# A change to a kernel

A Trainium2 kernel in Tile. Each change is traced through the code before it is run; then its result is given, and at the end why.

## The inputs

From the reference program:

~~~python
D_MODEL = 1024
BATCH = 1
SEQ = 256
DEPTH = 1
DEC_BATCH = 1
DEC_SEQ = 2048
PAST_LEN = 128
GLA_HEADS = 4
GLA_WIDTH = D_MODEL // 2
GLA_DV = GLA_WIDTH // GLA_HEADS
GLA_DK = GLA_DV // 2
GLA_KWIDTH = GLA_HEADS * GLA_DK
GLA_GATE_RANK = 16
GLA_GATE_TAU = 16.0
GLA_CHUNK = 64
SGU_HEADS = 4
SGU_WIDTH = D_MODEL // 4
SGU_HEAD_DIM = SGU_WIDTH // SGU_HEADS
SGU_CHUNK = 128
POOL_WINDOWS = (2, 4, 8, 16)
POOL_GROUPS = len(POOL_WINDOWS)
POOL_WIDTH = D_MODEL // 4
POOL_GROUP_DIM = POOL_WIDTH // POOL_GROUPS
MIX_WIDTH = GLA_WIDTH + SGU_WIDTH + POOL_WIDTH
D_FF = ((8 * D_MODEL // 3 + 127) // 128) * 128
EPS = 1e-6
IN_PARTS = (GLA_KWIDTH, GLA_KWIDTH, GLA_WIDTH, GLA_WIDTH, 2 * GLA_GATE_RANK,
            SGU_WIDTH, SGU_WIDTH, POOL_WIDTH)
IN_WIDTH = sum(IN_PARTS)
IN_SPLITS = tuple(int(s) for s in np.cumsum(IN_PARTS)[:-1])
kernel_name = "hybrid_gla_sgu_pool_encoder"
_first_inputs = setup_inputs
_narrow_inputs = setup_inputs
~~~

The reference program's inputs, by name, type and shape:

~~~text
x_prompt: float32 [1, 256, 1024]
x_sample: float32 [1, 2048, 1024]
norm1_g: float32 [1, 1024]
w_in: float32 [1, 1024, 2336]
gla_gate_w2: float32 [1, 2, 16, 256]
gla_gate_b: float32 [1, 2, 256]
gla_norm_g: float32 [1, 512]
sgu_ln_g: float32 [1, 256]
sgu_ln_b: float32 [1, 256]
sgu_w: float32 [1, 4, 128, 128]
sgu_b: float32 [1, 4, 128]
pool_w: float32 [1, 4, 64, 64]
pool_scale: float32 [1, 256]
w_o: float32 [1, 1024, 1024]
norm2_g: float32 [1, 1024]
w_ffn_in: float32 [1, 1024, 5632]
conv_w: float32 [1, 3, 2816]
conv_b: float32 [1, 2816]
w_ffn_out: float32 [1, 2816, 1024]
norm_f: float32 [1024]
~~~

## The kernel

This version passes the check below. Parts that the changes do not touch are left out, as marked.

~~~python
import heapq
from contextlib import ExitStack
import numpy as np
import concourse.bass as bass
import concourse.tile as tile
from concourse import mybir
from concourse._compat import with_exitstack
F32 = mybir.dt.float32
F32R = mybir.dt.float32r
U8 = mybir.dt.uint8
AF = mybir.ActivationFunctionType
ALU = mybir.AluOpType
PSUM = bass.MemoryType.PSUM
DRAM = bass.MemoryType.DRAM
P = 128
D = 1024
KD = D // P
S_SAMPLE = 2048
S_PROMPT = 256
T = S_SAMPLE + S_PROMPT
NT = T // P
DFF = 2816
NJ = DFF // P
EPS = 1e-6
W1C = 1312
W2C = 1024
NRAW = 4
G1 = (0, 512, 896, 1312)
PARTS = (5, 5, 4, 4, 4)
CW = 388
C_ID = 0
C_TF = 128
C_TB = 256
C_MF = 384
C_MB = 512
C_CI = 640
C_IW = 642
C_EL = 644
C_ER = 660
C_N = 676
V_G1 = 0
V_SO = 8
V_G2 = 16
V_NF = 24
V_SB = 32
V_CW = 36
V_CB = V_CW + 3 * NJ
V_N = V_CB + NJ
BLOCKS = [
# ... lines 50 to 53 left out
SUPERS = [(12, 4), (8, 4), (16, 2), (4, 4), (0, 4)]
class Pipe:
    def __init__(self):
        self.pos, self.n, self.heap = 0, 0, []
    def add(self, gen, delay=0):
        self.n += 1
        heapq.heappush(self.heap, (self.pos + delay, self.n, gen))
# ... lines 61 to 67 left out
    def tick(self):
        self.pos += 1
        while self.heap and self.heap[0][0] <= self.pos:
            self.step()
    def flush(self):
        while self.heap:
            self.step()
@with_exitstack
def trunk(ctx: ExitStack, tc: tile.TileContext, xT, wa, wb, gw2, gb, rows, wsT, plw, wo, w1, w2, vec, cst, yT):
    nc = tc.nc
    V, SC, GP, TE, SY = nc.vector, nc.scalar, nc.gpsimd, nc.tensor, nc.sync
    const = ctx.enter_context(tc.tile_pool(name="const", bufs=1))
    rawp = ctx.enter_context(tc.tile_pool(name="rawp", bufs=NRAW, side="right"))
    psp = ctx.enter_context(tc.tile_pool(name="psp", bufs=1, space=PSUM))
    dr = ctx.enter_context(tc.tile_pool(name="dr", bufs=1, space=DRAM))
    ctx.enter_context(tc.manual_schedule(engines={mybir.EngineType.PE}))
    def ps(name):
        return psp.tile([P, 512], F32, tag="ps", name=name, bufs=5)
    def pmt(name):
        return psp.tile([P, 512], F32, tag="pm", name=name, bufs=3)
    def rawt(name):
        return rawp.tile([P, 1024], F32, tag="raw", name=name)
    d_q = [dr.tile([P, 512], F32, name=f"dq{i}") for i in range(NT)]
    d_o = [dr.tile([P, 512], F32, name=f"do{i}") for i in range(NT)]
    d_e = [dr.tile([P, 512], F32, name=f"de{i}") for i in range(NT)]
    d_c = [dr.tile([P, 2, 2, P], F32, name=f"dc{i}") for i in range(NT)]
    d_w = [dr.tile([P, KD, P], F32, name=f"dw{c}") for c in range(KD)]
    d_x = {s: dr.tile([P, KD, n * P], F32, name=f"dx{s}") for s, n in SUPERS}
    cs = const.tile([P, C_N], F32, name="cs")
    vc = const.tile([P, V_N], F32, name="vc")
    ident = cs[:, C_ID:C_ID + P]
    tri = const.tile([P, 2, P], F32R, name="tri")
    msk = const.tile([P, 2, P], U8, name="msk")
    ones = const.tile([P, P], F32, name="ones")
    V.memset(ones, 1.0)
    mhalf = const.tile([P, 8], F32, name="mhalf")
    V.memset(mhalf, -0.5)
    rr = const.tile([P, NT], F32, name="rr")
    rh = const.tile([P, NT], F32, name="rh")
    cc = const.tile([P, NT, 4], F32, name="cc")
    def split(hi, lo, src, scale=None):
        if scale is None:
            SC.activation(hi, src, AF.Copy)
            V.tensor_tensor(out=lo, in0=src, in1=hi.bitcast(F32), op=ALU.subtract)
        else:
            SC.activation(hi, src, AF.Copy, scale=scale)
            V.scalar_tensor_tensor(out=lo, in0=src, scalar=scale, in1=hi.bitcast(F32),
                                   op0=ALU.mult, op1=ALU.subtract)
    def mm3(out, lh, ll, rhs_h, rhs_l, first, last):
        TE.matmul(out, lh, rhs_h, start=first, stop=False)
        TE.matmul(out, lh, rhs_l, start=False, stop=False)
        TE.matmul(out, ll, rhs_h, start=False, stop=last)
    h4 = lambda t_: t_.rearrange("p (h d) -> p h d", h=4)
    v4 = lambda t_: t_.rearrange("p (h e d) -> p h e d", h=4, e=2)
    pipe = Pipe()
    SC.preload_act_table_set("natural_log_exp_and_others")
    pre = {}
    with ExitStack() as st:
        wp = st.enter_context(tc.tile_pool(name="s1w", bufs=1))
        sp = st.enter_context(tc.tile_pool(name="s1", bufs=2))
        wh = [wp.tile([P, 2, W1C], F32R, name=f"wk{k}") for k in range(KD)]
        XW = 16 + P
        PAD = 8
        xs, post = {}, {}
        def load1(i):
            xt = sp.tile([P, KD, P], F32, tag="xt", name="xt")
            SY.dma_start(out=xt, in_=xT[i])
            xs[i] = [xt]
        def prep1(i):
            xt = xs[i][0]
            xh = sp.tile([P, KD, P], F32R, tag="xh", name="xh")
            xl = sp.tile([P, KD, P], F32R, tag="xl", name="xl")
            split(xh, xl, xt)
            sq = sp.tile([P, KD, P], F32, tag="sq", name="sq", bufs=1)
            SC.activation(sq, xt, AF.Square)
            GP.tensor_tensor(out=sq[:, 0:4], in0=sq[:, 0:4], in1=sq[:, 4:8], op=ALU.add)
            GP.tensor_tensor(out=sq[:, 0:2], in0=sq[:, 0:2], in1=sq[:, 2:4], op=ALU.add)
            GP.tensor_tensor(out=sq[:, 0], in0=sq[:, 0], in1=sq[:, 1], op=ALU.add)
            xs[i] = (xh, xl, sq)
# ... lines 147 to 164 left out
        for r in range(3):
            SY.dma_start(out=zr[32 * r:32 * r + 32, 0:512], in_=gw2)
        SY.dma_start(out=zr[96:98, 0:512], in_=gb)
        zw = wp.tile([98, 512], F32R, name="zw")
        SC.activation(zw, zr[:, 0:512], AF.Copy)
        V.tensor_tensor(out=zw[32:64], in0=zr[32:64, 0:512], in1=zw[32:64].bitcast(F32), op=ALU.subtract)
        zl = sp.tile([98, 512], F32R, tag="qd", name="zl")
        V.tensor_tensor(out=zl[96:98], in0=zr[96:98, 0:512], in1=zw[96:98].bitcast(F32), op=ALU.subtract)
        SY.dma_start(out=zw[97:98].bitcast(F32), in_=zl[97:98].bitcast(F32))
        pw = wp.tile([P, 2, P], F32, name="pw")
        SY.dma_start(out=pw, in_=plw)
        NZ = 2
        af = [wp.tile([P, 512], F32, name=f"af{i}") for i in range(NZ)]
        ab = [wp.tile([P, 512], F32, name=f"ab{i}") for i in range(NZ)]
        for t_ in af + ab:
            GP.memset(t_, 0.0)
        lrs = [wp.tile([98, P], F32R, name=f"lrs{i}") for i in range(NZ)]
        for t_ in lrs:
            GP.memset(t_[96:98].bitcast(F32), 1.0)
        def stat1(i):
            pss = ps("pss")
            TE.matmul(pss[:, 0:1], xs[i][2][:, 0], ones[:, 0:1], start=True, stop=True)
            ms = sp.tile([P, 1], F32, tag="ms", name="ms")
            V.tensor_scalar(out=ms, in0=pss[:, 0:1], scalar1=1.0 / D, scalar2=EPS, op0=ALU.mult, op1=ALU.add)
            GP.tensor_tensor(out=rr[:, i:i + 1], in0=ms, in1=mhalf[:, 0:1], op=ALU.pow)
            GP.tensor_scalar(out=rh[:, i:i + 1], in0=rr[:, i:i + 1], scalar1=0.5, scalar2=None, op0=ALU.mult)
        def main1(i):
            xh, xl, _ = xs[i]
            p1 = sp.tile([P, W1C], F32, tag="p1", name="p1")
            pm = [pmt(f"pm{g}") for g in range(3)]
            def mm(k, g):
                c0, c1 = G1[g], G1[g + 1]
                mm3(pm[g][:, 0:c1 - c0], xh[:, k], xl[:, k], wh[k][:, 0, c0:c1], wh[k][:, 1, c0:c1], k == 0, k == KD - 1)
                pipe.tick()
            def evac(g):
                c0, c1 = G1[g], G1[g + 1]
                SC.activation(p1[:, c0:c1], pm[g][:, 0:c1 - c0], AF.Copy, scale=rr[:, i:i + 1])
            if i in (0, NT - 1):
                for k in range(KD):
                    for g in (2, 0, 1):
                        mm(k, g)
                    if k == 4:
                        stat1(i)
                for g in (2, 0, 1):
                    evac(g)
                pipe.add(post1(i, p1), 2)
            else:
                for g in (2, 0, 1):
                    for k in range(KD):
                        mm(k, g)
                        if g == 2 and k == 2:
                            stat1(i)
                    evac(g)
                    if g == 2:
                        pipe.add(post1(i, p1), 3)
            return p1
        state = {}
        def post1(i, p1):
# ... lines 223 to 227 left out
            lr3 = sp.tile([P, 3, 32], F32, tag="lr3", name="lr3", bufs=1)
# ... lines 229 to 236 left out
            xp = sp.tile([P, 2, 2 * PAD + P], F32, tag="xp", name="xp", bufs=3)
# ... lines 238 to 241 left out
            e1 = sp.tile([P, 512], F32, tag="e1", name="e1", bufs=1)
# ... lines 243 to 245 left out
            la = sp.tile([P, 512], F32, tag="la", name="la", bufs=1)
            V.scalar_tensor_tensor(out=la, in0=pz, scalar=0.0, in1=e1, op0=ALU.min, op1=ALU.subtract)
            lah = sp.tile([P, 512], F32R, tag="lah", name="lah", bufs=1)
            lal = sp.tile([P, 512], F32R, tag="lal", name="lal", bufs=1)
# ... lines 250 to 271 left out
            qd = sp.tile([P, 512], F32, tag="qd", name="qd")
            kd = sp.tile([P, 512], F32, tag="kd", name="kd")
            SC.activation(qd, pg, AF.Exp)
            SC.activation(kd, pg, AF.Exp, scale=-1.0)
            ee = sp.tile([P, 4, 2], F32, tag="ee", name="ee")
# ... lines 277 to 290 left out
            qT = sp.tile([P, 512], F32, tag="qT", name="qT")
            kT = sp.tile([P, 512], F32, tag="kT", name="kT", bufs=1)
# ... lines 293 to 299 left out
            if not last_of:
                nx = sp.tile([P, 512], F32, tag="sx", name="sx")
# ... lines 302 to 320 left out
            at = sp.tile([P, 512], F32, tag="at", name="at", bufs=1)
# ... lines 322 to 326 left out
            os_ = sp.tile([P, 512], F32, tag="os", name="os", bufs=1)
            SC.activation(os_, po, AF.Copy)
            GP.dma_start(out=d_o[i], in_=os_)
        def pool_tile(i, xp, first, last):
            W = 2 * PAD + P
            s2 = sp.tile([P, 2, W], F32, tag="s2", name="s2", bufs=1)
            s4 = sp.tile([P, 2, W], F32, tag="s4", name="s4", bufs=1)
            s8 = sp.tile([P, W], F32, tag="s8", name="s8", bufs=1)
            s16 = sp.tile([P, W], F32, tag="s16", name="s16", bufs=1)
# ... lines 336 to 339 left out
            dd = sp.tile([P, 2, P], F32, tag="dd", name="dd", bufs=1)
# ... lines 341 to 350 left out
            co = sp.tile([P, 2, 2, P], F32R, tag="co", name="co", bufs=1)
# ... lines 352 to 366 left out
        for i in range(NT):
# ... lines 368 to 375 left out
                pre[k] = rawt("rawb")
                SY.dma_start(out=pre[k], in_=wb[k])
            main1(i)
            if i == NT - 1:
                pipe.flush()
    with ExitStack() as st:
        wp = st.enter_context(tc.tile_pool(name="s2w", bufs=1, reuse_waits="tile"))
        sp = st.enter_context(tc.tile_pool(name="s2", bufs=2, reuse_waits="tile"))
        wh = [wp.tile([P, 2, W2C], F32R, name=f"vk{k}") for k in range(KD)]
        ws = wp.tile([P, 4, P], F32, name="ws")
        rw = wp.tile([P, 512], F32, name="rw")
        xs, ld = {}, {}
        def load2(i):
            xt = sp.tile([P, KD, P], F32, tag="xt", name="xt2", bufs=1)
            SY.dma_start(out=xt, in_=xT[i])
            first_of, last_of = i in (0, 16), i in (15, 17)
            sl = sp.tile([P, 512], F32, tag="sl", name="sl", bufs=3)
            if last_of:
                GP.memset(sl[64:128], 0.0)
            else:
                SY.dma_start(out=sl[64:128], in_=d_e[i][64:128])
            if first_of:
                GP.memset(sl[0:64], 0.0)
            else:
                SY.dma_start(out=sl[0:64], in_=d_e[i - 1][0:64])
            qT = sp.tile([P, 512], F32, tag="qT", name="qT2")
            SY.dma_start(out=qT, in_=d_q[i])
            oi = sp.tile([P, 512], F32, tag="oi", name="oi")
            SY.dma_start(out=oi, in_=d_o[i])
            xh = sp.tile([P, KD, P], F32R, tag="xh", name="xh2")
            xl = sp.tile([P, KD, P], F32R, tag="xl", name="xl2")
            split(xh, xl, xt)
            if not last_of:
                pv_ = ld[i + 1][0]
                for h in range(4):
                    V.scalar_tensor_tensor(out=sl[64:128, h * P:(h + 1) * P], in0=pv_[64:128, h * P:(h + 1) * P],
                                           scalar=cc[64:128, i, h:h + 1], in1=sl[64:128, h * P:(h + 1) * P],
                                           op0=ALU.mult, op1=ALU.add)
            xs[i] = (xh, xl)
            ld[i] = (sl, qT, oi)
        def gla2(i, box):
            sl, qT, oi = ld[i]
            po = ps("po2")
            for h in range(4):
                TE.matmul(po[:, h * P:(h + 1) * P], qT[:, h * P:(h + 1) * P], sl[:, h * P:(h + 1) * P], start=True, stop=True)
            V.tensor_tensor(out=oi, in0=po, in1=oi, op=ALU.add)
            sq = sp.tile([P, 512], F32, tag="sq", name="sq2", bufs=1)
            SC.activation(sq, oi, AF.Square)
            so = sp.tile([P, 4], F32, tag="so", name="so")
            V.tensor_reduce(out=so, in_=h4(sq), axis=mybir.AxisListType.X, op=ALU.add)
            V.tensor_scalar(out=so, in0=so, scalar1=1.0 / P, scalar2=EPS, op0=ALU.mult, op1=ALU.add)
            GP.tensor_tensor(out=so, in0=so, in1=mhalf[:, 0:4], op=ALU.pow)
            V.tensor_scalar(out=so, in0=so, scalar1=rh[:, i:i + 1], scalar2=None, op0=ALU.mult)
            box["so"] = so
            return
            yield 0
        def sgu2(i, pm, mh, ml, t0):
            uv = sp.tile([P, 512], F32, tag="uv", name="uv")
            SC.activation(uv, pm, AF.Gelu_apprx_tanh, scale=rr[:, i:i + 1])
            bs = sp.tile([P, 8], F32, tag="bs", name="bs")
            V.bn_stats(out=bs[:, 0:6], in_=uv[:, 256:512])
            mv = sp.tile([P, 2], F32, tag="mv", name="mv")
            V.bn_aggr(out=mv, in_=bs[:, 0:6])
            V.tensor_scalar(out=mv[:, 1:2], in0=mv[:, 1:2], scalar1=EPS, scalar2=None, op0=ALU.add)
            GP.tensor_tensor(out=mv[:, 1:2], in0=mv[:, 1:2], in1=mhalf[:, 0:1], op=ALU.pow)
            vn = sp.tile([P, 256], F32, tag="vn", name="vn")
            V.tensor_scalar(out=vn, in0=uv[:, 256:512], scalar1=mv[:, 0:1], scalar2=mv[:, 1:2],
                            op0=ALU.subtract, op1=ALU.mult)
            V.tensor_tensor(out=vn, in0=vn, in1=rw[:, 0:256], op=ALU.mult)
            V.tensor_tensor(out=vn, in0=vn, in1=rw[:, 256:512], op=ALU.add)
            yield 8
            pb = ps("pb")
            for h in range(4):
                TE.matmul(pb[:, h * 64:(h + 1) * 64], ws[:, h], vn[:, h * 64:(h + 1) * 64], start=True, stop=True)
            for h in range(4):
                V.scalar_tensor_tensor(out=uv[:, h * 64:(h + 1) * 64], in0=pb[:, h * 64:(h + 1) * 64],
                                       scalar=vc[:, V_SB + h:V_SB + h + 1], in1=uv[:, h * 64:(h + 1) * 64],
                                       op0=ALU.add, op1=ALU.mult)
            yield 4
            pt = ps("ptu")
            for b in range(2):
                TE.transpose(pt[:, b * P:(b + 1) * P], uv[:, b * P:(b + 1) * P], ident)
            split(mh[:, 4:6, t0:t0 + P], ml[:, 4:6, t0:t0 + P], pt[:, 0:256].rearrange("p (b t) -> p b t", t=P))
        def gate2(i, pm, box, mh, ml, t0):
            oi, so = ld[i][2], box["so"]
            th = sp.tile([P, 512], F32, tag="th", name="th")
            SC.activation(th, pm, AF.Tanh, scale=rh[:, i:i + 1])
            V.scalar_tensor_tensor(out=th, in0=th, scalar=1.0, in1=pm, op0=ALU.add, op1=ALU.mult)
            for h in range(4):
                V.scalar_tensor_tensor(out=th[:, h * P:(h + 1) * P], in0=oi[:, h * P:(h + 1) * P],
                                       scalar=so[:, h:h + 1], in1=th[:, h * P:(h + 1) * P], op0=ALU.mult, op1=ALU.mult)
            yield 6
            pt = ps("ptg")
            for b in range(4):
                TE.transpose(pt[:, b * P:(b + 1) * P], th[:, b * P:(b + 1) * P], ident)
            split(mh[:, 0:4, t0:t0 + P], ml[:, 0:4, t0:t0 + P], pt.rearrange("p (b t) -> p b t", t=P))
        def main2(i, first, mh, ml, t0):
            SY.dma_start(out=mh[:, 6:8, t0:t0 + P].bitcast(F32), in_=d_c[i][:, 0])
            SY.dma_start(out=ml[:, 6:8, t0:t0 + P].bitcast(F32), in_=d_c[i][:, 1])
            xh, xl = xs[i]
            box = {}
            pipe.add(gla2(i, box), 2)
            pm = [pmt(f"qm{g}") for g in range(2)]
            def mm(k, g):
                mm3(pm[g], xh[:, k], xl[:, k], wh[k][:, 0, g * 512:(g + 1) * 512], wh[k][:, 1, g * 512:(g + 1) * 512],
                    k == 0, k == KD - 1)
                pipe.tick()
            if first:
                for k in range(KD):
                    for g in (1, 0):
                        mm(k, g)
                pipe.add(sgu2(i, pm[1], mh, ml, t0))
            else:
                for k in range(KD):
                    mm(k, 1)
                pipe.add(sgu2(i, pm[1], mh, ml, t0))
                for k in range(KD):
                    mm(k, 0)
            pipe.add(gate2(i, pm[0], box, mh, ml, t0))
        def wo_load(c):
            raw = rawt("rawp")
            rv = raw.rearrange("p (k n) -> p k n", k=KD)
            SY.dma_start(out=rv, in_=d_w[c])
            oh = sp.tile([P, KD, P], F32R, tag="oh", name="oh")
            ol = sp.tile([P, KD, P], F32R, tag="ol", name="ol")
            split(oh, ol, rv)
            return oh, ol
        def xr_load(s, m, c):
            xr = sp.tile([P, 4, P], F32, tag="xr", name="xr")
            SY.dma_start(out=xr[:, 0:m], in_=xT[s:s + m, :, c].rearrange("i p t -> p i t"))
            return xr
        def out2(s, m, mh, ml):
            n = m * P
            nxt = wo_load(0), xr_load(s, m, 0)
            for c in range(KD):
                (oh, ol), xr = nxt
                if c + 1 < KD:
                    nxt = wo_load(c + 1), xr_load(s, m, c + 1)
                pw_ = pmt("pw")
                for k in range(KD):
                    mm3(pw_[:, 0:n], oh[:, k], ol[:, k], mh[:, k, 0:n], ml[:, k, 0:n], k == 0, k == KD - 1)
                xf = xr.rearrange("p a t -> p (a t)")[:, 0:n]
                V.tensor_tensor(out=xf, in0=pw_[:, 0:n], in1=xf, op=ALU.add)
                GP.dma_start(out=d_x[s][:, c], in_=xf)
        seq = [(s, m, i) for s, m in SUPERS for i in reversed(range(s, s + m))]
        load2(seq[0][2])
        for k in range(KD):
            if k not in pre:
# ... lines 524 to 528 left out
        due = None
        for n, (s, m, i) in enumerate(seq):
            if i == s + m - 1:
                mh = sp.tile([P, KD, 512], F32R, tag="mh", name="mh", bufs=1)
                ml = sp.tile([P, KD, 512], F32R, tag="ml", name="ml", bufs=1)
            if n + 1 < len(seq):
                load2(seq[n + 1][2])
            main2(i, n == 0, mh, ml, (i - s) * P)
            if due is not None:
                out2(*due)
                due = None
            if i == s:
                due = (s, m, mh, ml)
        pipe.flush()
        out2(*due)
    with ExitStack() as st:
        xp_ = st.enter_context(tc.tile_pool(name="fx", bufs=1, reuse_waits="tile"))
        up_ = st.enter_context(tc.tile_pool(name="fu", bufs=1, reuse_waits="tile"))
        sp = st.enter_context(tc.tile_pool(name="fs", bufs=2, reuse_waits="tile"))
        def rsq(x2, off, n):
            acc = None
            for k in range(KD):
                s = sp.tile([P, CW], F32, tag="tm", name="nsq")
                SC.activation(s[:, 0:n], x2[:, k, off:off + n], AF.Square)
                if acc is None:
                    acc = s
                    s = sp.tile([P, CW], F32, tag="nac", name="nac", bufs=1)
                    first = acc
                    acc = s
                elif first is not None:
                    GP.tensor_tensor(out=acc[:, 0:n], in0=first[:, 0:n], in1=s[:, 0:n], op=ALU.add)
                    first = None
                else:
                    GP.tensor_tensor(out=acc[:, 0:n], in0=acc[:, 0:n], in1=s[:, 0:n], op=ALU.add)
            yield
            starts = list(range(0, n - P + 1, P))
            if n % P:
                starts.append(n - P)
            pn = ps("pn")
            nb = len(starts)
            for b, c0 in enumerate(starts):
                TE.matmul(pn[:, b:b + 1], acc[:, c0:c0 + P], ones[:, 0:1], start=True, stop=True)
            r = sp.tile([P, 4], F32, tag="rt", name="rt")
            V.tensor_scalar(out=r[:, 0:nb], in0=pn[:, 0:nb], scalar1=1.0 / D, scalar2=EPS, op0=ALU.mult, op1=ALU.add)
            GP.tensor_tensor(out=r[:, 0:nb], in0=r[:, 0:nb], in1=mhalf[:, 0:nb], op=ALU.pow)
            dg = sp.tile([P, CW], F32, tag="dg", name="dg", bufs=1)
            for b, c0 in enumerate(starts):
                w = min(P, n - b * P)
                V.tensor_scalar(out=dg[:, b * P:b * P + w], in0=ident[:, P - w:P], scalar1=r[:, b:b + 1], scalar2=None, op0=ALU.mult)
            yield
            pr = ps("pr")
            TE.matmul(pr[:, 0:n], ones, dg[:, 0:n], start=True, stop=True)
            yield pr
        def run(g):
            out = None
            for out in g:
                pass
            return out
        def load_chunk(segs, slot):
            x2 = xp_.tile([P, KD, CW], F32, tag=f"x2{slot}", name="x2", bufs=1)
            col, outs = 0, []
            for (base, S, s0, n) in segs:
                lo, hi = s0 - 1, s0 + n + 1
                if lo < 0:
                    GP.memset(x2[:, :, col:col + 1], 0.0)
                if hi > S:
                    GP.memset(x2[:, :, col + n + 1:col + n + 2], 0.0)
                for s, m in SUPERS:
                    a, e = max(lo, s * P - base, 0), min(hi, (s + m) * P - base, S)
                    if a < e:
                        o = base - s * P
                        SY.dma_start(out=x2[:, :, col + a - lo:col + e - lo], in_=d_x[s][:, :, o + a:o + e])
                outs.append((col + 1, n, base + s0))
                col += n + 2
            return x2, col, outs
        def norm_chunk(x2, ni, slot):
            pr = run(rsq(x2, 0, ni))
            hh = xp_.tile([P, KD, CW], F32R, tag=f"hh{slot}", name="hh", bufs=1)
            hl = xp_.tile([P, KD, CW], F32R, tag=f"hl{slot}", name="hl", bufs=1)
            for k in range(KD):
                tm = sp.tile([P, CW], F32, tag="tm", name="tm")
                V.scalar_tensor_tensor(out=tm[:, 0:ni], in0=x2[:, k, 0:ni], scalar=vc[:, V_G2 + k:V_G2 + k + 1],
                                       in1=pr[:, 0:ni], op0=ALU.mult, op1=ALU.mult)
                split(hh[:, k, 0:ni], hl[:, k, 0:ni], tm[:, 0:ni])
            return hh, hl
        fw = {}
        def prep1_(j):
            out = []
            for e in range(2):
                raw = rawt("rawf")
                rv = raw.rearrange("p (k n) -> p k n", k=KD)
                SY.dma_start(out=rv, in_=w1[j][:, e])
                fh = up_.tile([P, KD, P], F32R, tag="fh", name="fh", bufs=3)
                fl = up_.tile([P, KD, P], F32R, tag="fl", name="fl", bufs=3)
                split(fh, fl, rv)
                out.append((fh, fl))
            fw[j] = out
        def ffn1(j, hs, us):
            (ah, al), (gh, gl) = fw.pop(j)
            out = []
            for (hh, hl, ni) in hs:
                no = ni - 2
                pa = pmt("fa")
                for k in range(KD):
                    mm3(pa[:, 0:ni], ah[:, k], al[:, k], hh[:, k, 0:ni], hl[:, k, 0:ni], k == 0, k == KD - 1)
                pu = ps("fu")
                for k in range(KD):
                    mm3(pu[:, 0:no], gh[:, k], gl[:, k], hh[:, k, 1:1 + no], hl[:, k, 1:1 + no], k == 0, k == KD - 1)
                t0 = sp.tile([P, CW], F32, tag="t0", name="t0")
                cw = lambda e: vc[:, V_CW + e * NJ + j:V_CW + e * NJ + j + 1]
                SC.activation(t0[:, 0:no], pa[:, 1:1 + no], AF.Identity, scale=cw(1), bias=vc[:, V_CB + j:V_CB + j + 1])
                V.scalar_tensor_tensor(out=t0[:, 0:no], in0=pa[:, 0:no], scalar=cw(0), in1=t0[:, 0:no], op0=ALU.mult, op1=ALU.add)
                V.scalar_tensor_tensor(out=t0[:, 0:no], in0=pa[:, 2:2 + no], scalar=cw(2), in1=t0[:, 0:no], op0=ALU.mult, op1=ALU.add)
                SC.activation(t0[:, 0:no], t0[:, 0:no], AF.Silu)
                V.tensor_tensor(out=t0[:, 0:no], in0=t0[:, 0:no], in1=pu[:, 0:no], op=ALU.mult)
                uh = up_.tile([P, CW - 2], F32R, tag="uh", name="uh", bufs=2 * PARTS[0] + 2)
                ul = up_.tile([P, CW - 2], F32R, tag="ul", name="ul", bufs=2 * PARTS[0] + 2)
                split(uh[:, 0:no], ul[:, 0:no], t0[:, 0:no])
                out.append((uh, ul))
            us[j] = out
        gw = {}
        def prep2(j0, n, c):
            raw = rawt("rawg")
            rv = raw.rearrange("p (k n) -> p k n", k=KD)[:, 0:n]
            SY.dma_start(out=rv, in_=w2[c][:, j0:j0 + n])
            gh = up_.tile([P, PARTS[0], P], F32R, tag="gh", name="gh", bufs=2)
            gl = up_.tile([P, PARTS[0], P], F32R, tag="gl", name="gl", bufs=2)
            split(gh[:, 0:n], gl[:, 0:n], rv)
            gw[j0, c] = gh, gl
        def ffn2(j0, n, c, xs, us):
            gh, gl = gw.pop((j0, c))
            for q, (x2, ni, outs) in xs:
                no = ni - 2
                py = pmt("py")
                for k in range(n):
                    uh, ul = us[j0 + k][q]
                    mm3(py[:, 0:no], gh[:, k], gl[:, k], uh[:, 0:no], ul[:, 0:no], k == 0, k == n - 1)
                V.tensor_tensor(out=x2[:, c, 1:1 + no], in0=py[:, 0:no], in1=x2[:, c, 1:1 + no], op=ALU.add)
        def finish(x2, ni, outs):
            no = ni - 2
            pr = run(rsq(x2, 1, no))
            for k in range(KD):
                V.scalar_tensor_tensor(out=x2[:, k, 1:1 + no], in0=x2[:, k, 1:1 + no], scalar=vc[:, V_NF + k:V_NF + k + 1],
                                       in1=pr[:, 0:no], op0=ALU.mult, op1=ALU.mult)
                if k % 4 == 3:
                    for (col, n, t) in outs:
                        SY.dma_start(out=yT[:, k - 3:k + 1, t:t + n], in_=x2[:, k - 3:k + 1, col:col + n])
        starts = [sum(PARTS[:q]) for q in range(len(PARTS))]
        prep1_(0)
        xs = [load_chunk(segs, q) for q, segs in enumerate(BLOCKS[0])]
        hs = [norm_chunk(x2, ni, q) + (ni,) for q, (x2, ni, outs) in enumerate(xs)]
        late = []
        for bi, blk in enumerate(BLOCKS):
            final = bi == len(BLOCKS) - 1
            us = {}
            todo = list(range(NJ))
            if not final:
                nxs = [load_chunk(segs, 2 * ((bi + 1) % 2) + q) for q, segs in enumerate(BLOCKS[bi + 1])]
            for q, n in enumerate(PARTS):
                j0 = starts[q]
                while todo and todo[0] < min(j0 + n + 1, NJ):
                    j = todo.pop(0)
                    if j + 1 < NJ:
                        prep1_(j + 1)
                    elif not final:
                        prep1_(0)
                    ffn1(j, hs, us)
                    if j == 1:
                        for a in late:
                            finish(*a)
                        late = []
                lastq = q == len(PARTS) - 1
                if lastq and not final:
                    hs = [norm_chunk(x2, ni, q_) + (ni,) for q_, (x2, ni, outs) in enumerate(nxs)]
                xe = list(enumerate(xs))
                jobs = [(c, xe) for c in range(KD)]
                if lastq and final:
                    jobs = [(c, [e]) for e in xe for c in range(KD)]
                prep2(j0, n, jobs[0][0])
                for t_, (c, sel) in enumerate(jobs):
                    if t_ + 1 < len(jobs):
                        prep2(j0, n, jobs[t_ + 1][0])
                    ffn2(j0, n, c, sel, us)
                    if lastq and final and c == KD - 1:
                        finish(*sel[0][1])
            if not final:
                late = xs
                xs = nxs
def _consts():
    c = np.zeros((P, C_N), np.float32)
    t = np.arange(P)
    c[:, C_ID:C_ID + P] = np.eye(P)
    s, i = t[:, None], t[None, :]
    c[:, C_TF:C_TF + P] = (1.0 * ((i >= 64) & (s >= 64) & (s <= i)) - 1.0 * ((i < 64) & (s > i) & (s < 64))) / 16.0
    c[:, C_TB:C_TB + P] = (1.0 * ((i < 64) & (s >= i) & (s < 64)) - 1.0 * ((i >= 64) & (s >= 64) & (s < i))) / 16.0
    c[:, C_MF:C_MF + P] = s <= i
    c[:, C_MB:C_MB + P] = s >= i
    c[:, C_CI:C_CI + 2] = (t[:, None] // 64 == np.arange(2)[None]) / 16.0
    win = np.array([[2, 8], [4, 16]])
    for half in range(2):
        rows = slice(64 * half, 64 * half + 64)
        for b in range(2):
            w = int(win[half, b])
            h = w // 2
            c[rows, C_IW + b] = 1.0 / w
            for u in range(8):
                left = min(u, h) + h
                right = h + min(h, 8 - u)
                c[rows, C_EL + 8 * b + u] = w / left
                c[rows, C_ER + 8 * b + u] = w / right
    return c
def kernel(**inputs):
# ... lines 741 to 766 left out
    so = np.concatenate([g["gla_norm_g"][0], np.ones(256, f), g["pool_scale"][0]])
# ... lines 768 to 774 left out
    args = [nc.dram_tensor(f"in_{n}", a.shape, mybir.dt.from_np(a.dtype), kind="ExternalInput").ap() for n, a in arrays.items()]
    y = nc.dram_tensor("out_y", (P, KD, T), F32, kind="ExternalOutput").ap()
# ... lines 777 to 784 left out
~~~

## The check

Each version is built for the chip and then run in the instruction-level simulator with its race detector on. The run must end, and the outputs must be finite and agree with the reference within bounds. A version can fail by a data race, a semaphore race, a deadlock, NaN or inf, wrong values, a read of memory that it has not written, or a refusal by the build. The simulator fills memory that was never written with NaN and refuses most reads of bytes that still belong to an earlier tile. Tile gives a tile its slot at its first write; tiles of one tag take their slots in the order in which the code first writes them, while other ready work may be reordered; a deadlock over slots is found when the kernel is built.

## Change 1, to the kernel above

~~~diff
--- before.py
+++ after.py
@@ -122,21 +122,26 @@
     pipe = Pipe()
     SC.preload_act_table_set("natural_log_exp_and_others")
     pre = {}
-    with ExitStack() as st:
-        wp = st.enter_context(tc.tile_pool(name="s1w", bufs=1))
-        sp = st.enter_context(tc.tile_pool(name="s1", bufs=2))
+    def pool(name, bufs, side=None):
+        return tc.alloc_tile_pool(name=name, bufs=bufs, side=side, reuse_waits="tile")
+    xpool = pool("xpool", 2)
+    if True:
+        w1p = pool("s1w", 1)
+        wp = w1p
+        s1p = pool("s1", 2, "right")
+        sp = s1p
         wh = [wp.tile([P, 2, W1C], F32R, name=f"wk{k}") for k in range(KD)]
         XW = 16 + P
         PAD = 8
         xs, post = {}, {}
         def load1(i):
-            xt = sp.tile([P, KD, P], F32, tag="xt", name="xt")
+            xt = xpool.tile([P, KD, P], F32, tag="xt", name="xt")
             SY.dma_start(out=xt, in_=xT[i])
             xs[i] = [xt]
         def prep1(i):
             xt = xs[i][0]
-            xh = sp.tile([P, KD, P], F32R, tag="xh", name="xh")
-            xl = sp.tile([P, KD, P], F32R, tag="xl", name="xl")
+            xh = xpool.tile([P, KD, P], F32R, tag="xh", name="xh")
+            xl = xpool.tile([P, KD, P], F32R, tag="xl", name="xl")
             split(xh, xl, xt)
             sq = sp.tile([P, KD, P], F32, tag="sq", name="sq", bufs=1)
             SC.activation(sq, xt, AF.Square)
@@ -165,20 +170,20 @@
         for r in range(3):
             SY.dma_start(out=zr[32 * r:32 * r + 32, 0:512], in_=gw2)
         SY.dma_start(out=zr[96:98, 0:512], in_=gb)
-        zw = wp.tile([98, 512], F32R, name="zw")
+        zw = sp.tile([98, 512], F32R, name="zw", bufs=1)
         SC.activation(zw, zr[:, 0:512], AF.Copy)
         V.tensor_tensor(out=zw[32:64], in0=zr[32:64, 0:512], in1=zw[32:64].bitcast(F32), op=ALU.subtract)
         zl = sp.tile([98, 512], F32R, tag="qd", name="zl")
         V.tensor_tensor(out=zl[96:98], in0=zr[96:98, 0:512], in1=zw[96:98].bitcast(F32), op=ALU.subtract)
         SY.dma_start(out=zw[97:98].bitcast(F32), in_=zl[97:98].bitcast(F32))
-        pw = wp.tile([P, 2, P], F32, name="pw")
+        pw = sp.tile([P, 2, P], F32, name="pw", bufs=1)
         SY.dma_start(out=pw, in_=plw)
         NZ = 2
-        af = [wp.tile([P, 512], F32, name=f"af{i}") for i in range(NZ)]
-        ab = [wp.tile([P, 512], F32, name=f"ab{i}") for i in range(NZ)]
+        af = [sp.tile([P, 512], F32, name=f"af{i}", bufs=1) for i in range(NZ)]
+        ab = [sp.tile([P, 512], F32, name=f"ab{i}", bufs=1) for i in range(NZ)]
         for t_ in af + ab:
             GP.memset(t_, 0.0)
-        lrs = [wp.tile([98, P], F32R, name=f"lrs{i}") for i in range(NZ)]
+        lrs = [sp.tile([98, P], F32R, name=f"lrs{i}", bufs=1) for i in range(NZ)]
         for t_ in lrs:
             GP.memset(t_[96:98].bitcast(F32), 1.0)
         def stat1(i):
@@ -376,20 +381,21 @@
                 pre[k] = rawt("rawb")
                 SY.dma_start(out=pre[k], in_=wb[k])
             main1(i)
-            if i == NT - 1:
-                pipe.flush()
-    with ExitStack() as st:
-        wp = st.enter_context(tc.tile_pool(name="s2w", bufs=1, reuse_waits="tile"))
-        sp = st.enter_context(tc.tile_pool(name="s2", bufs=2, reuse_waits="tile"))
+        w1p.release()
+    if True:
+        w2p = pool("s2w", 1)
+        wp = w2p
+        s2p = pool("s2", 2)
+        sp2 = s2p
         wh = [wp.tile([P, 2, W2C], F32R, name=f"vk{k}") for k in range(KD)]
         ws = wp.tile([P, 4, P], F32, name="ws")
         rw = wp.tile([P, 512], F32, name="rw")
         xs, ld = {}, {}
         def load2(i):
-            xt = sp.tile([P, KD, P], F32, tag="xt", name="xt2", bufs=1)
+            xt = xpool.tile([P, KD, P], F32, tag="xt", name="xt2")
             SY.dma_start(out=xt, in_=xT[i])
             first_of, last_of = i in (0, 16), i in (15, 17)
-            sl = sp.tile([P, 512], F32, tag="sl", name="sl", bufs=3)
+            sl = sp2.tile([P, 512], F32, tag="sl", name="sl", bufs=3)
             if last_of:
                 GP.memset(sl[64:128], 0.0)
             else:
@@ -398,12 +404,12 @@
                 GP.memset(sl[0:64], 0.0)
             else:
                 SY.dma_start(out=sl[0:64], in_=d_e[i - 1][0:64])
-            qT = sp.tile([P, 512], F32, tag="qT", name="qT2")
+            qT = sp2.tile([P, 512], F32, tag="qT", name="qT2")
             SY.dma_start(out=qT, in_=d_q[i])
-            oi = sp.tile([P, 512], F32, tag="oi", name="oi")
+            oi = sp2.tile([P, 512], F32, tag="oi", name="oi")
             SY.dma_start(out=oi, in_=d_o[i])
-            xh = sp.tile([P, KD, P], F32R, tag="xh", name="xh2")
-            xl = sp.tile([P, KD, P], F32R, tag="xl", name="xl2")
+            xh = xpool.tile([P, KD, P], F32R, tag="xh", name="xh2")
+            xl = xpool.tile([P, KD, P], F32R, tag="xl", name="xl2")
             split(xh, xl, xt)
             if not last_of:
                 pv_ = ld[i + 1][0]
@@ -419,9 +425,9 @@
             for h in range(4):
                 TE.matmul(po[:, h * P:(h + 1) * P], qT[:, h * P:(h + 1) * P], sl[:, h * P:(h + 1) * P], start=True, stop=True)
             V.tensor_tensor(out=oi, in0=po, in1=oi, op=ALU.add)
-            sq = sp.tile([P, 512], F32, tag="sq", name="sq2", bufs=1)
+            sq = sp2.tile([P, 512], F32, tag="sq", name="sq2", bufs=1)
             SC.activation(sq, oi, AF.Square)
-            so = sp.tile([P, 4], F32, tag="so", name="so")
+            so = sp2.tile([P, 4], F32, tag="so", name="so")
             V.tensor_reduce(out=so, in_=h4(sq), axis=mybir.AxisListType.X, op=ALU.add)
             V.tensor_scalar(out=so, in0=so, scalar1=1.0 / P, scalar2=EPS, op0=ALU.mult, op1=ALU.add)
             GP.tensor_tensor(out=so, in0=so, in1=mhalf[:, 0:4], op=ALU.pow)
@@ -429,16 +435,16 @@
             box["so"] = so
             return
             yield 0
-        def sgu2(i, pm, mh, ml, t0):
-            uv = sp.tile([P, 512], F32, tag="uv", name="uv")
+        def sgu2(i, pm, get, t0, d):
+            uv = sp2.tile([P, 512], F32, tag="uv", name="uv")
             SC.activation(uv, pm, AF.Gelu_apprx_tanh, scale=rr[:, i:i + 1])
-            bs = sp.tile([P, 8], F32, tag="bs", name="bs")
+            bs = sp2.tile([P, 8], F32, tag="bs", name="bs")
             V.bn_stats(out=bs[:, 0:6], in_=uv[:, 256:512])
-            mv = sp.tile([P, 2], F32, tag="mv", name="mv")
+            mv = sp2.tile([P, 2], F32, tag="mv", name="mv")
             V.bn_aggr(out=mv, in_=bs[:, 0:6])
             V.tensor_scalar(out=mv[:, 1:2], in0=mv[:, 1:2], scalar1=EPS, scalar2=None, op0=ALU.add)
             GP.tensor_tensor(out=mv[:, 1:2], in0=mv[:, 1:2], in1=mhalf[:, 0:1], op=ALU.pow)
-            vn = sp.tile([P, 256], F32, tag="vn", name="vn")
+            vn = sp2.tile([P, 256], F32, tag="vn", name="vn")
             V.tensor_scalar(out=vn, in0=uv[:, 256:512], scalar1=mv[:, 0:1], scalar2=mv[:, 1:2],
                             op0=ALU.subtract, op1=ALU.mult)
             V.tensor_tensor(out=vn, in0=vn, in1=rw[:, 0:256], op=ALU.mult)
@@ -451,27 +457,35 @@
                 V.scalar_tensor_tensor(out=uv[:, h * 64:(h + 1) * 64], in0=pb[:, h * 64:(h + 1) * 64],
                                        scalar=vc[:, V_SB + h:V_SB + h + 1], in1=uv[:, h * 64:(h + 1) * 64],
                                        op0=ALU.add, op1=ALU.mult)
-            yield 4
+            yield 4 + d
+            mh, ml = get()
             pt = ps("ptu")
             for b in range(2):
                 TE.transpose(pt[:, b * P:(b + 1) * P], uv[:, b * P:(b + 1) * P], ident)
             split(mh[:, 4:6, t0:t0 + P], ml[:, 4:6, t0:t0 + P], pt[:, 0:256].rearrange("p (b t) -> p b t", t=P))
-        def gate2(i, pm, box, mh, ml, t0):
+        def gate2(i, pm, box, get, t0, d):
             oi, so = ld[i][2], box["so"]
-            th = sp.tile([P, 512], F32, tag="th", name="th")
+            th = sp2.tile([P, 512], F32, tag="th", name="th")
             SC.activation(th, pm, AF.Tanh, scale=rh[:, i:i + 1])
             V.scalar_tensor_tensor(out=th, in0=th, scalar=1.0, in1=pm, op0=ALU.add, op1=ALU.mult)
             for h in range(4):
                 V.scalar_tensor_tensor(out=th[:, h * P:(h + 1) * P], in0=oi[:, h * P:(h + 1) * P],
                                        scalar=so[:, h:h + 1], in1=th[:, h * P:(h + 1) * P], op0=ALU.mult, op1=ALU.mult)
-            yield 6
+            yield 6 + d
+            mh, ml = get()
             pt = ps("ptg")
             for b in range(4):
                 TE.transpose(pt[:, b * P:(b + 1) * P], th[:, b * P:(b + 1) * P], ident)
             split(mh[:, 0:4, t0:t0 + P], ml[:, 0:4, t0:t0 + P], pt.rearrange("p (b t) -> p b t", t=P))
-        def main2(i, first, mh, ml, t0):
+        def pool2(i, get, t0):
+            mh, ml = get()
             SY.dma_start(out=mh[:, 6:8, t0:t0 + P].bitcast(F32), in_=d_c[i][:, 0])
             SY.dma_start(out=ml[:, 6:8, t0:t0 + P].bitcast(F32), in_=d_c[i][:, 1])
+            return
+            yield
+        def main2(i, n, get, t0):
+            d = max(0, 30 - 16 * n)
+            pipe.add(pool2(i, get, t0), 6 + d)
             xh, xl = xs[i]
             box = {}
             pipe.add(gla2(i, box), 2)
@@ -480,31 +494,32 @@
                 mm3(pm[g], xh[:, k], xl[:, k], wh[k][:, 0, g * 512:(g + 1) * 512], wh[k][:, 1, g * 512:(g + 1) * 512],
                     k == 0, k == KD - 1)
                 pipe.tick()
-            if first:
+            if n == 0:
                 for k in range(KD):
                     for g in (1, 0):
                         mm(k, g)
-                pipe.add(sgu2(i, pm[1], mh, ml, t0))
+                pipe.add(sgu2(i, pm[1], get, t0, d))
             else:
                 for k in range(KD):
                     mm(k, 1)
-                pipe.add(sgu2(i, pm[1], mh, ml, t0))
+                pipe.add(sgu2(i, pm[1], get, t0, d))
                 for k in range(KD):
                     mm(k, 0)
-            pipe.add(gate2(i, pm[0], box, mh, ml, t0))
+            pipe.add(gate2(i, pm[0], box, get, t0, d))
         def wo_load(c):
             raw = rawt("rawp")
             rv = raw.rearrange("p (k n) -> p k n", k=KD)
             SY.dma_start(out=rv, in_=d_w[c])
-            oh = sp.tile([P, KD, P], F32R, tag="oh", name="oh")
-            ol = sp.tile([P, KD, P], F32R, tag="ol", name="ol")
+            oh = box2["o"].tile([P, KD, P], F32R, tag="oh", name="oh")
+            ol = box2["o"].tile([P, KD, P], F32R, tag="ol", name="ol")
             split(oh, ol, rv)
             return oh, ol
         def xr_load(s, m, c):
-            xr = sp.tile([P, 4, P], F32, tag="xr", name="xr")
+            xr = box2["o"].tile([P, 4, P], F32, tag="xr", name="xr")
             SY.dma_start(out=xr[:, 0:m], in_=xT[s:s + m, :, c].rearrange("i p t -> p i t"))
             return xr
-        def out2(s, m, mh, ml):
+        def out2(s, m, get, between=None):
+            mh, ml = get()
             n = m * P
             nxt = wo_load(0), xr_load(s, m, 0)
             for c in range(KD):
@@ -514,9 +529,21 @@
                 pw_ = pmt("pw")
                 for k in range(KD):
                     mm3(pw_[:, 0:n], oh[:, k], ol[:, k], mh[:, k, 0:n], ml[:, k, 0:n], k == 0, k == KD - 1)
+                    if between is not None:
+                        pipe.tick()
                 xf = xr.rearrange("p a t -> p (a t)")[:, 0:n]
                 V.tensor_tensor(out=xf, in0=pw_[:, 0:n], in1=xf, op=ALU.add)
                 GP.dma_start(out=d_x[s][:, c], in_=xf)
+        box2 = {}
+        def getter(s):
+            def get():
+                if "o" not in box2:
+                    s1p.release()
+                    box2["o"] = pool("s2o", 2, "right")
+                if s not in box2:
+                    box2[s] = tuple(box2["o"].tile([P, KD, 512], F32R, tag=f"m{a}", name=f"m{a}", bufs=1) for a in "hl")
+                return box2[s]
+            return get
         seq = [(s, m, i) for s, m in SUPERS for i in reversed(range(s, s + m))]
         load2(seq[0][2])
         for k in range(KD):
@@ -529,30 +556,31 @@
         due = None
         for n, (s, m, i) in enumerate(seq):
             if i == s + m - 1:
-                mh = sp.tile([P, KD, 512], F32R, tag="mh", name="mh", bufs=1)
-                ml = sp.tile([P, KD, 512], F32R, tag="ml", name="ml", bufs=1)
+                get = getter(s)
             if n + 1 < len(seq):
                 load2(seq[n + 1][2])
-            main2(i, n == 0, mh, ml, (i - s) * P)
+            main2(i, n, get, (i - s) * P)
             if due is not None:
                 out2(*due)
                 due = None
             if i == s:
-                due = (s, m, mh, ml)
+                due = (s, m, get)
         pipe.flush()
-        out2(*due)
-    with ExitStack() as st:
-        xp_ = st.enter_context(tc.tile_pool(name="fx", bufs=1, reuse_waits="tile"))
-        up_ = st.enter_context(tc.tile_pool(name="fu", bufs=1, reuse_waits="tile"))
-        sp = st.enter_context(tc.tile_pool(name="fs", bufs=2, reuse_waits="tile"))
+        s2p.release()
+        w2p.release()
+        xpool.release()
+    if True:
+        xp_ = pool("fx", 1)
+        spf = pool("fs", 2)
+        wp_ = pool("fw", 1)
         def rsq(x2, off, n):
             acc = None
             for k in range(KD):
-                s = sp.tile([P, CW], F32, tag="tm", name="nsq")
+                s = spf.tile([P, CW], F32, tag="tm", name="nsq")
                 SC.activation(s[:, 0:n], x2[:, k, off:off + n], AF.Square)
                 if acc is None:
                     acc = s
-                    s = sp.tile([P, CW], F32, tag="nac", name="nac", bufs=1)
+                    s = spf.tile([P, CW], F32, tag="nac", name="nac", bufs=1)
                     first = acc
                     acc = s
                 elif first is not None:
@@ -560,7 +588,7 @@
                     first = None
                 else:
                     GP.tensor_tensor(out=acc[:, 0:n], in0=acc[:, 0:n], in1=s[:, 0:n], op=ALU.add)
-            yield
+            yield 20
             starts = list(range(0, n - P + 1, P))
             if n % P:
                 starts.append(n - P)
@@ -568,22 +596,17 @@
             nb = len(starts)
             for b, c0 in enumerate(starts):
                 TE.matmul(pn[:, b:b + 1], acc[:, c0:c0 + P], ones[:, 0:1], start=True, stop=True)
-            r = sp.tile([P, 4], F32, tag="rt", name="rt")
+            r = spf.tile([P, 4], F32, tag="rt", name="rt")
             V.tensor_scalar(out=r[:, 0:nb], in0=pn[:, 0:nb], scalar1=1.0 / D, scalar2=EPS, op0=ALU.mult, op1=ALU.add)
             GP.tensor_tensor(out=r[:, 0:nb], in0=r[:, 0:nb], in1=mhalf[:, 0:nb], op=ALU.pow)
-            dg = sp.tile([P, CW], F32, tag="dg", name="dg", bufs=1)
+            dg = spf.tile([P, CW], F32, tag="dg", name="dg", bufs=1)
             for b, c0 in enumerate(starts):
                 w = min(P, n - b * P)
                 V.tensor_scalar(out=dg[:, b * P:b * P + w], in0=ident[:, P - w:P], scalar1=r[:, b:b + 1], scalar2=None, op0=ALU.mult)
-            yield
+            yield 8
             pr = ps("pr")
             TE.matmul(pr[:, 0:n], ones, dg[:, 0:n], start=True, stop=True)
-            yield pr
-        def run(g):
-            out = None
-            for out in g:
-                pass
-            return out
+            return pr
         def load_chunk(segs, slot):
             x2 = xp_.tile([P, KD, CW], F32, tag=f"x2{slot}", name="x2", bufs=1)
             col, outs = 0, []
@@ -601,16 +624,16 @@
                 outs.append((col + 1, n, base + s0))
                 col += n + 2
             return x2, col, outs
-        def norm_chunk(x2, ni, slot):
-            pr = run(rsq(x2, 0, ni))
+        def norm_chunk(x2, ni, slot, res):
+            pr = yield from rsq(x2, 0, ni)
             hh = xp_.tile([P, KD, CW], F32R, tag=f"hh{slot}", name="hh", bufs=1)
             hl = xp_.tile([P, KD, CW], F32R, tag=f"hl{slot}", name="hl", bufs=1)
             for k in range(KD):
-                tm = sp.tile([P, CW], F32, tag="tm", name="tm")
+                tm = spf.tile([P, CW], F32, tag="tm", name="tm")
                 V.scalar_tensor_tensor(out=tm[:, 0:ni], in0=x2[:, k, 0:ni], scalar=vc[:, V_G2 + k:V_G2 + k + 1],
                                        in1=pr[:, 0:ni], op0=ALU.mult, op1=ALU.mult)
                 split(hh[:, k, 0:ni], hl[:, k, 0:ni], tm[:, 0:ni])
-            return hh, hl
+            res.append((hh, hl, ni))
         fw = {}
         def prep1_(j):
             out = []
@@ -618,8 +641,8 @@
                 raw = rawt("rawf")
                 rv = raw.rearrange("p (k n) -> p k n", k=KD)
                 SY.dma_start(out=rv, in_=w1[j][:, e])
-                fh = up_.tile([P, KD, P], F32R, tag="fh", name="fh", bufs=3)
-                fl = up_.tile([P, KD, P], F32R, tag="fl", name="fl", bufs=3)
+                fh = wp_.tile([P, KD, P], F32R, tag="fh", name="fh", bufs=3)
+                fl = wp_.tile([P, KD, P], F32R, tag="fl", name="fl", bufs=3)
                 split(fh, fl, rv)
                 out.append((fh, fl))
             fw[j] = out
@@ -631,10 +654,12 @@
                 pa = pmt("fa")
                 for k in range(KD):
                     mm3(pa[:, 0:ni], ah[:, k], al[:, k], hh[:, k, 0:ni], hl[:, k, 0:ni], k == 0, k == KD - 1)
+                    pipe.tick()
                 pu = ps("fu")
                 for k in range(KD):
                     mm3(pu[:, 0:no], gh[:, k], gl[:, k], hh[:, k, 1:1 + no], hl[:, k, 1:1 + no], k == 0, k == KD - 1)
-                t0 = sp.tile([P, CW], F32, tag="t0", name="t0")
+                    pipe.tick()
+                t0 = spf.tile([P, CW], F32, tag="t0", name="t0")
                 cw = lambda e: vc[:, V_CW + e * NJ + j:V_CW + e * NJ + j + 1]
                 SC.activation(t0[:, 0:no], pa[:, 1:1 + no], AF.Identity, scale=cw(1), bias=vc[:, V_CB + j:V_CB + j + 1])
                 V.scalar_tensor_tensor(out=t0[:, 0:no], in0=pa[:, 0:no], scalar=cw(0), in1=t0[:, 0:no], op0=ALU.mult, op1=ALU.add)
@@ -663,10 +688,11 @@
                 for k in range(n):
                     uh, ul = us[j0 + k][q]
                     mm3(py[:, 0:no], gh[:, k], gl[:, k], uh[:, 0:no], ul[:, 0:no], k == 0, k == n - 1)
+                    pipe.tick()
                 V.tensor_tensor(out=x2[:, c, 1:1 + no], in0=py[:, 0:no], in1=x2[:, c, 1:1 + no], op=ALU.add)
         def finish(x2, ni, outs):
             no = ni - 2
-            pr = run(rsq(x2, 1, no))
+            pr = yield from rsq(x2, 1, no)
             for k in range(KD):
                 V.scalar_tensor_tensor(out=x2[:, k, 1:1 + no], in0=x2[:, k, 1:1 + no], scalar=vc[:, V_NF + k:V_NF + k + 1],
                                        in1=pr[:, 0:no], op0=ALU.mult, op1=ALU.mult)
@@ -674,18 +700,22 @@
                     for (col, n, t) in outs:
                         SY.dma_start(out=yT[:, k - 3:k + 1, t:t + n], in_=x2[:, k - 3:k + 1, col:col + n])
         starts = [sum(PARTS[:q]) for q in range(len(PARTS))]
+        xs = [load_chunk(segs, q) for q, segs in enumerate(BLOCKS[0])]
+        hs = []
+        for q, (x2, ni, outs) in enumerate(xs):
+            pipe.add(norm_chunk(x2, ni, q, hs), 24 if q == 0 else 28)
         prep1_(0)
-        xs = [load_chunk(segs, q) for q, segs in enumerate(BLOCKS[0])]
-        hs = [norm_chunk(x2, ni, q) + (ni,) for q, (x2, ni, outs) in enumerate(xs)]
-        late = []
+        out2(*due, between=pipe)
+        pipe.flush()
+        box2["o"].release()
+        up_ = pool("fu", 1)
         for bi, blk in enumerate(BLOCKS):
             final = bi == len(BLOCKS) - 1
             us = {}
             todo = list(range(NJ))
-            if not final:
-                nxs = [load_chunk(segs, 2 * ((bi + 1) % 2) + q) for q, segs in enumerate(BLOCKS[bi + 1])]
             for q, n in enumerate(PARTS):
                 j0 = starts[q]
+                lastq = q == len(PARTS) - 1
                 while todo and todo[0] < min(j0 + n + 1, NJ):
                     j = todo.pop(0)
                     if j + 1 < NJ:
@@ -693,13 +723,12 @@
                     elif not final:
                         prep1_(0)
                     ffn1(j, hs, us)
-                    if j == 1:
-                        for a in late:
-                            finish(*a)
-                        late = []
-                lastq = q == len(PARTS) - 1
+                    if j == 10 and not final:
+                        nxs = [load_chunk(segs, 2 * ((bi + 1) % 2) + q_) for q_, segs in enumerate(BLOCKS[bi + 1])]
                 if lastq and not final:
-                    hs = [norm_chunk(x2, ni, q_) + (ni,) for q_, (x2, ni, outs) in enumerate(nxs)]
+                    nhs = []
+                    for q_, (x2, ni, outs) in enumerate(nxs):
+                        pipe.add(norm_chunk(x2, ni, q_, nhs), 1 + 4 * q_)
                 xe = list(enumerate(xs))
                 jobs = [(c, xe) for c in range(KD)]
                 if lastq and final:
@@ -710,10 +739,15 @@
                         prep2(j0, n, jobs[t_ + 1][0])
                     ffn2(j0, n, c, sel, us)
                     if lastq and final and c == KD - 1:
-                        finish(*sel[0][1])
-            if not final:
-                late = xs
-                xs = nxs
+                        pipe.add(finish(*sel[0][1]))
+            if final:
+                pipe.flush()
+            else:
+                for q_, a in enumerate(xs):
+                    pipe.add(finish(*a), 30 + 40 * q_)
+                xs, hs = nxs, nhs
+        for p_ in (up_, wp_, spf, xp_):
+            p_.release()
 def _consts():
     c = np.zeros((P, C_N), np.float32)
     t = np.arange(P)
~~~

### Trace

1. The diff, hunk by hunk.
 - Pools become `alloc_tile_pool` with explicit release: `xpool` (tags xt, xh, xl, 2 slots each), `w1p` on the left, `s1p` on the right; `zw`, `pw`, `af`, `ab`, `lrs` move to `s1p`.
 - The flush after the last `main1` goes; `w1p.release()`, then `w2p` and `s2p` open while `s1p` lives.
 - `load2`, `gla2`, `sgu2`, `gate2` use `sp2`/`xpool`; `xt` gets 2 slots.
 - `sgu2`/`gate2` take `get` and `d`, yielding `4 + d` and `6 + d`; `pool2` is a new generator loading columns 6:8 of mh/ml; `main2` sets `d = max(0, 30 - 16 * n)`.
 - `getter` releases `s1p`, opens `s2o` (oh, ol, xr, mh, ml); the last `out2` moves into the FFN section and ticks.
 - The FFN section: `rsq`, `norm_chunk`, `finish` become pipe generators; ticks in `ffn1`/`ffn2`; next loads at j == 10; `fx`, `fs`, `fw`, `fu` with releases.

2. Space while `s1p` overlaps stage 2, with 32-byte rounding. const is 5536, xpool 24576, w2p 65536 + 4096 = 69632. s2p: sl 6144, qT 4096, oi 4096, sq 2048, uv 4096, vn 2048, th 4096, small 192: 26816. The left side is 126560. The right side is rawp 16384 plus the printed s1p tiles: sq 4096, zw 2048, qd 4096, kd 4096, pw 1024, af/ab 8192, lrs 1024, p1 10496, xp 3456, lr3 384, e1/la/lah/lal 8192, qT 4096, kT 2048, sx 4096, at/os 4096, s2..s16 3456, dd 1024, co 2048, small 128: 68096. The sum is 211040. The Trainium skill's SBUF page gives 224 KiB less 16 KiB, 212992. The printed tiles fit by about 1,800 bytes; lines 147 to 164 and parts of post1 are left out, so hidden tiles cannot be counted.

3. Space later. With `s2o` (53248) and fx 99328, fs 9344, fw 24576: 5536 + 133248 + 16384 + 53248 = 208416, fits by about 4,400. After its release, fu (24 × 1568 + 10240 = 47872) gives 203040. Release order: s2p, w2p, xpool on the left; s1p, then s2o, above rawp on the right; finally fu, fw, fs, fx. All last-in, first-out.

4. Do late post1 steps see rebound names? `sp` stays `s1p`, since stage 2 uses `sp2`; `wh` is rebound, but the printed user in stage 1 is `main1`, already done. post1 is partly left out, so whether it ends before `s1p.release()` (first get at tick 36 after the last `main1`) cannot be shown.

5. Ticks of stage 2, counted from 0 at the first `main2`. Each `mm` ticks once, so `main2` takes 16 ticks. `step` is left out; the earlier protocol (`add` pushes `self.pos + delay`, generators yield a number) is taken as a push of the current position plus the yield.
 - n=0, d=30: sgu2 added at 16, starts at 17 (writes uv); pb matmul at 17+8 = 25; `yield 34`, transposes at 59.
 - n=1, d=14: added at 24, starts at 25 (writes uv); pb at 33; `yield 18`, transposes at 51.
 - n=2, d=0: added at 40, starts at 41 (writes uv); pb at 49; `yield 4`, transposes at 53.
 If instead the key were counted from the due position, every figure drops by one and the order stays 48 before 50 and 58.

6. How many uv slots are there? `uv = sp2.tile([P, 512], F32, tag="uv", name="uv")` carries no `bufs`, and `s2p = pool("s2", 2)` gives two. uv(0) and uv(1) hold both. Their last accessors are `TE.transpose(pt[...], uv[...], ident)` at ticks 59 and 51. Thus uv(2), first written by the Gelu at tick 41, cannot get a slot until one of those transposes has run.

7. Can TensorE reach them? The kernel opens `tc.manual_schedule(engines={mybir.EngineType.PE})`, so TensorE instructions stand in code order. The skill's TensorE page says matmuls start and finish in program order, only weight loads being pulled ahead. Before tick 51 comes tick 49: `TE.matmul(pb[...], ws[:, h], vn[...])` of n=2. Its vn comes from `in0=uv[:, 256:512]` of uv(2). So pb(2) waits for vn(2), vn(2) for uv(2), uv(2) for the transposes of uv(1) or uv(0), and those stand behind pb(2) on TensorE. The cycle is closed.

8. Could it be broken elsewhere? Reordering ACT, VectorE or GpSimd work frees no uv slot, because both releases need the TensorE transposes. A release of uv(1) at its pb (tick 33) is ruled out, since the code reads uv afterwards. Before the change the yields were 4 for every n: transposes of n=0 at 29 and of n=1 at 37, both ahead of uv(2) at 41. The added `d` makes the cycle.

9. th has two slots also: th(0) and th(1) are transposed at 53 (17+36 and 33+20), th(2) is written at 49 and transposed at 55. No TensorE instruction before 53 reads th(2), so that tag alone makes no cycle.

10. mh/ml, one slot: the first super's steps end at tick 71, and its `out2` runs after tick 80. pool2 of n=4 asks for the next mh at 70; that DMA waits for `out2`, while the TensorE transposes into it stand at 81 or later, after `out2`. This closes.

11. FFN norms: q=1 starts 4 ticks after q=0 and wants the single `nac`, freed by pn(0). pn(0) precedes pn(1) on TensorE and needs nothing of q=1; the oh/ol splits use other tags and may go ahead. `dg` likewise: pr(0) stands before pr(1). hs fills in order at 52 and 56, inside the 64 ticks of `out2`. Block 2's load at j == 10 follows block 0's finish, due by tick 98. BLOCKS is left out, so whether block 0 avoids the last super is not shown.

12. Weighing: the uv cycle is certain on every schedule that keeps TensorE in code order, and is a slot deadlock met at build. The hidden post1 length and BLOCKS contents are only possible faults. The forecast is a deadlock over tag uv at the third `sgu2`.

Verdict before the run: it deadlocks (chance of passing: 7 in 100).

### Result

The version deadlocked.

~~~text
DeadlockException: Deadlock detected!
Tile oh_4716 (needed by I-4718, InstActivation from kernel.py::110) is waiting for a slot of tag 'oh' (without tag= or offset=, a tile's tag is its name) of pool 's2o' (bufs=2); all of that tag's slots are held by oh_4673, oh_4681.
Tile uv_4368 (needed by I-4369, InstActivation from kernel.py::440) is waiting for a slot of tag 'uv' (without tag= or offset=, a tile's tag is its name) of pool 's2' (bufs=2); all of that tag's slots are held by uv_4138, uv_4217.
Tile oi_4408 (needed by I-4409, InstDMACopy from kernel.py::410) is waiting for a slot of tag 'oi' (without tag= or offset=, a tile's tag is its name) of pool 's2' (bufs=2); all of that tag's slots are held by oi_4123, oi_4288.
Tile qT2_4552 (needed by I-4553, InstDMACopy from kernel.py::408) is waiting for a slot of tag 'qT' of pool 's2' (bufs=2); all of that tag's slots are held by qT2_4286, qT2_4406.
Tile mh_4618 (needed by I-4620, InstDMACopy from kernel.py::482) is waiting for a slot of tag 'mh' (without tag= or offset=, a tile's tag is its name) of pool 's2o' (bufs=1); all of that tag's slots are held by mh_4345.
Tile ml_4619 (needed by I-4621, InstDMACopy from kernel.py::483) is waiting for a slot of tag 'ml' (without tag= or offset=, a tile's tag is its name) of pool 's2o' (bufs=1); all of that tag's slots are held by ml_4346.
Tile xr_4720 (needed by I-4721, InstDMACopy from kernel.py::519) is waiting for a slot of tag 'xr' (without tag= or offset=, a tile's tag is its name) of pool 's2o' (bufs=2); all of that tag's slots are held by xr_4677, xr_4685.
Tile th_4423 (needed by I-4424, InstActivation from kernel.py::469) is waiting for a slot of tag 'th' (without tag= or offset=, a tile's tag is its name) of pool 's2' (bufs=2); all of that tag's slots are held by th_4150, th_4303.
Tile xh2_4556 (needed by I-4558, InstActivation from kernel.py::110) is waiting for a slot of tag 'xh' of pool 'xpool' (bufs=2); all of that tag's slots are held by xh2_4290, xh2_4410.
[cut]
~~~

## Trying a fix

Steps 6 and 7 found this: `uv_4368` is the third tile of tag 'uv', and its holders `uv_4138` and `uv_4217` await transposes behind the third `pb`. `yield 4 + d` set it off. A repair must place one transpose before tick 49 while keeping the first `get` at 36.

~~~diff
--- before.py
+++ after.py
@@ -458,5 +458,5 @@
                                        scalar=vc[:, V_SB + h:V_SB + h + 1], in1=uv[:, h * 64:(h + 1) * 64],
                                        op0=ALU.add, op1=ALU.mult)
-            yield 4 + d
+            yield 4 + d // 3
             mh, ml = get()
             pt = ps("ptu")
~~~

The uv transposes move to ticks 39 and 41, ahead of the third pb at 49, and after pool2's first get at 36, so the release of s1p does not move. No bytes are added; a third uv slot would cost 2048 against about 1,800 counted free. The th transposes stay at 53, before any TensorE use of the third th. The left-out BLOCKS and post1 lines, and faults behind the deadlock, remain the risk. Chance of passing: 66 in 100.

The patched version passed the check.

The pass bears out that moving the `uv` transposes to 39 and 41 breaks the cycle; it was not run on a chip. The patch cures the fault and gives up 20 of the 30 ticks and 10 of the 14 that the change added in `sgu2`; `gate2` and `pool2` keep their delays. The try's "must place one transpose before tick 49" is too strong: putting the third `pb` after 51 would also break the cycle. "keeping the first `get` at 36" guards the left-out `post1` lines; no run shows 36 is needed.

## Why change 1 failed

A slot is freed only after its tile's last access, and `manual_schedule` keeps the PE in code order. So the transpose that frees a `uv` slot has to stand on TensorE before the first instruction there that needs the waiting tile. The code settles this; the message does not print the PE edge. Before the change a plain `yield 4` kept the transposes ahead of the third `uv`. The `oi`, `th`, `mh` and `oh` entries are likely downstream.

On a chip. The build stops while the instructions are being ordered, so no program exists and nothing reaches a chip.

The trace in hindsight. The forecast was right. Steps 5 to 7 decided it.

Step 3 is false in "fs 9344": with step 2's 32-byte rounding it is 9472, so the total is 208544, fitting by about 4,300, and the later total is 203168, not 203040; the verdict is unaffected. Step 5 is false in "every figure drops by one": the starts at 17, 25 and 41 stay, since `tick` raises `pos` before the test. The order 48, 50, 58 still holds.

Steps 2, 4 and 11 rested on left-out lines, and step 5 on the left-out `step`. The failure does not settle the doubt of step 11. The patched version keeps the same pools and the late `s1p.release()`, still first due at 36, and passes the check with them.

To carry over. When a change delays a pipelined step that holds a slot, run the first iterations by hand. Check that the instruction freeing the slot still stands, on the engine kept in code order, before the first instruction there that needs the tile waiting for it, directly or through other tiles, as `pb` needs `uv` through `vn`.
